# A change to a kernel

A Trainium2 kernel in Tile for eight cores. Each change is traced through the code before it is run; then its result is given, and at the end why.

## The inputs

From the reference program:

~~~python
D_MODEL = 1024
BATCH = 1
SEQ = 512
DEPTH = 1
HEAD_DIM = 64
DSA_HEADS = 8
DSA_LATENT = 128
IDX_HEADS = 8
IDX_DIM = 32
DSA_TOPK_MAX = 256
NSA_HEADS = 8
NSA_KV_HEADS = 2
NSA_GROUP = NSA_HEADS // NSA_KV_HEADS
CMP_LEN = 32
CMP_STRIDE = 16
CMP_HIDDEN = 128
SLC_LEN = 64
SLC_TOPN = 16
WINDOW = 512
FORCE_BONUS = 1e6
Q_BLOCK = 128
D_FF = 4 * D_MODEL
RMS_EPS = 1e-6
NEG_INF = -1e30
WIDTH_A = DSA_HEADS * HEAD_DIM
WIDTH_B = NSA_HEADS * HEAD_DIM
NSA_KV_W = NSA_KV_HEADS * HEAD_DIM
COL_SIZES = (WIDTH_A, DSA_LATENT, IDX_HEADS * IDX_DIM, IDX_DIM, IDX_HEADS,
             WIDTH_B, 6 * NSA_KV_W, 3 * NSA_HEADS, 2 * D_MODEL)
D_IN = WIDTH_A + DSA_LATENT + IDX_HEADS * IDX_DIM + IDX_DIM + IDX_HEADS + WIDTH_B + 6 * NSA_KV_W + 3 * NSA_HEADS + 2 * D_MODEL
kernel_name = "hybrid_dsa_nsa_gated_block"
_drawn_inputs = setup_float32
def setup_float32(seed: int = 0) -> dict:
    key = jax.random.key(0)
    ks = jax.random.split(key, 24)
    f32 = jnp.float32
    L, dh = DEPTH, HEAD_DIM
    def nrm(k, shape, scale):
        return jax.random.normal(k, shape, f32) * scale
    def gain(k, n):
        return 1.0 + 0.05 * jax.random.normal(k, (DEPTH, n), f32)
    return {
        "x": nrm(ks[0], (BATCH, SEQ, D_MODEL), 1.0),
        "g_mix": gain(ks[1], D_MODEL),
        "w_in": nrm(ks[2], (L, D_MODEL, D_IN), D_MODEL ** -0.5),
        "g_q_a": gain(ks[3], dh),
        "g_k_a": gain(ks[4], dh),
        "g_lat_a": gain(ks[5], DSA_LATENT),
        "w_uk_a": nrm(ks[6], (L, DSA_LATENT, dh), DSA_LATENT ** -0.5),
        "w_uv_a": nrm(ks[7], (L, DSA_LATENT, dh), DSA_LATENT ** -0.5),
        "g_q_b": gain(ks[8], dh),
        "g_kc_b": gain(ks[9], dh),
        "g_ks_b": gain(ks[10], dh),
        "g_kw_b": gain(ks[11], dh),
        "pe_cmp_b": nrm(ks[12], (L, CMP_LEN, dh), 0.1),
        "phi_k1_b": nrm(ks[13], (L, CMP_LEN * dh, CMP_HIDDEN), (CMP_LEN * dh) ** -0.5),
        "phi_k2_b": nrm(ks[14], (L, CMP_HIDDEN, dh), CMP_HIDDEN ** -0.5),
        "phi_v1_b": nrm(ks[15], (L, CMP_LEN * dh, CMP_HIDDEN), (CMP_LEN * dh) ** -0.5),
        "phi_v2_b": nrm(ks[16], (L, CMP_HIDDEN, dh), CMP_HIDDEN ** -0.5),
        "w_up_a": nrm(ks[17], (L, WIDTH_A, D_MODEL), WIDTH_A ** -0.5),
        "w_up_b": nrm(ks[18], (L, WIDTH_B, D_MODEL), WIDTH_B ** -0.5),
        "w_out": nrm(ks[19], (L, D_MODEL, D_MODEL), D_MODEL ** -0.5),
        "g_mlp": gain(ks[20], D_MODEL),
        "w_ff1": nrm(ks[21], (L, D_MODEL, D_FF), D_MODEL ** -0.5),
        "w_ff2": nrm(ks[22], (L, D_FF, D_MODEL), D_FF ** -0.5),
    }
def setup_float32(seed=0):
    import zlib
    import numpy as np
    out = dict(_drawn_inputs(seed))
    spreads = {}
    factors = {'g_q_a': 5.941,
     'g_k_a': 7.701,
     'g_lat_a': 3.301,
     'g_q_b': 8.0,
     'g_kc_b': 23.464,
     'g_ks_b': 8.0,
     'g_kw_b': 8.0,
     'pe_cmp_b': 3.113}
    for name, (base, spread) in spreads.items():
        noise = np.random.default_rng([zlib.crc32(name.encode()), seed]).standard_normal(out[name].shape)
        drawn = base * np.exp(spread * noise) if base else spread * noise
        out[name] = __import__('jax').numpy.asarray(drawn.astype(out[name].dtype))
    for name, factor in factors.items():
        out[name] = (out[name] * factor).astype(out[name].dtype)
    return out
def setup_inputs():
    return {k: jnp.asarray(v).astype(jnp.bfloat16) for k, v in setup_float32(0).items()}
~~~

## The kernel

This version passes the check below. Parts that the changes do not touch are left out, as marked.

~~~python
import numpy as np
import ml_dtypes
from contextlib import ExitStack
from concourse import mybir
import concourse.bass as bass
BF = mybir.dt.bfloat16
F16 = mybir.dt.float16
F32 = mybir.dt.float32
ACT = mybir.ActivationFunctionType
ALU = mybir.AluOpType
AX = mybir.AxisListType
NEG = -1e30
EPS = 1e-6
G8 = [list(range(8))]
C8 = ("core_a", "core_b", "hbm")
SYNC = mybir.DependencyInfo(mybir.DependencyClass.Sync, mybir.DependencyReason.DATA)
def input_shard_spec():
    return {
        "w_ff1": (None, None, C8),
        "w_ff2": (None, C8, None),
    }
def _tables():
# ... lines 23 to 31 left out
    U = np.zeros((128, 2, 8, 16))
# ... lines 33 to 54 left out
def kernel(tc, ins, outs):
    nc = tc.nc
    V, A, T, SP, PL = nc.vector, nc.scalar, nc.tensor, nc.sync, nc.gpsimd
# ... lines 58 to 65 left out
    vb_dram = nc.dram_tensor("vb_all", [64, 8, 256], F16)
    va_dram = nc.dram_tensor("va_all", [64, 8, 128], F16)
    with ExitStack() as es:
        P = es.enter_context(tc.sbuf_pool(name="sb", bufs=1))
        W2 = es.enter_context(tc.sbuf_pool(name="w2", bufs=5))
        psA = es.enter_context(tc.psum_pool(name="psA", bufs=2))
        psS = es.enter_context(tc.psum_pool(name="psS", bufs=3))
        psT = es.enter_context(tc.psum_pool(name="psT", bufs=2))
        psO = es.enter_context(tc.psum_pool(name="psO", bufs=1))
        def bank(pool, shape):
            n = int(np.prod(shape[1:]))
            t = pool.tile([128, 512], F32, tag="b", name="ps")
            ap = t[0:shape[0], 0:n]
            if len(shape) == 3:
                ap = ap.rearrange("p (a b) -> p a b", a=shape[1])
            elif len(shape) == 4:
                ap = ap.rearrange("p (a b c) -> p a b c", a=shape[1], b=shape[2])
            return ap
        es2 = ExitStack()
        pe_ = es2.enter_context(tc.sbuf_pool(name="early", bufs=1))
        early = {"xo", "junk", "widx", "wk4", "wkv", "wqb", "hT32", "dg", "kI", "acc"}
        WE = es2.enter_context(tc.sbuf_pool(name="we", bufs=2))
        def sb(name, shape, dt=BF, pool=None):
            return (pool or (pe_ if name in early else P)).tile(shape, dt, name=name)
# ... lines 90 to 92 left out
        A.dma_start(out=ident_t[:], in_=id_d[:, :])
        gm = sb("gm", [16, 128])
        A.dma_start(out=gm[0:8, :], in_=ins["g_mix"].rearrange("o (k p) -> (o k) p", p=128))
        A.dma_start(out=gm[8:16, :], in_=ins["g_mlp"].rearrange("o (k p) -> (o k) p", p=128))
# ... lines 97 to 110 left out
        def load(out, in_, after=None, small=False):
            d = SP.dma_start(out=out, in_=in_)
            if small:
                return
            n = 3 if es2 is not None and "loop" not in keep else 2
            if len(bulk) >= n:
                tc.add_manual_dep(d.ins, bulk[-n].ins.name, SYNC, reason="throttle")
            if after is not None:
                tc.add_manual_dep(d.ins, after.ins.name, SYNC, reason="order")
            bulk.append(d)
# ... lines 121 to 132 left out
        def loads2(after):
# ... lines 134 to 142 left out
            for kv, nm in enumerate("kv"):
                src = ins["phi_%s1_b" % nm][0].rearrange("(l r d) h -> r d l h", l=4, r=8)[bass.ds(pid, 1)].rearrange("o d l h -> (o d) l h")
                load(w1[:, kv], src, small=True)
            load(wc[:], wsrc[:, :, 512:640])
            SP.dma_start(out=wukv[:, 0], in_=ins["w_uk_a"][0])
# ... lines 148 to 152 left out
        def loads3(after):
            load(wgm[:], wsrc[:, :, bass.ds(pid * 256 + 2240, 256)], after)
            srcb = ins["w_up_b"][0].rearrange("(s q d) c -> s d q c", s=2, q=4, d=64)
            for s in range(2):
                load(wup[64 * s:64 * s + 64, 1], srcb[s])
            srca = ins["w_up_a"][0].rearrange("(q p) c -> p q c", q=4)
            for q in range(0, 4, 2):
                load(wup[:, 0, q:q + 2], srca[:, q:q + 2])
# ... lines 161 to 164 left out
        U = cbf[:, 280:536].rearrange("p (m c) -> p m c", m=2)
# ... lines 166 to 177 left out
        KT = sb("KT", [128, 8, 2, 64], F16)
# ... lines 179 to 181 left out
        gall = sb("gall", [128, 8, 2, 64], F16)
        xall = [sb("xall%d" % i, [128, 8, 8, n]) for i, n in enumerate((8, 24, 32))]
        xres = [sb("xres%d" % i, [128, 8, 32], F32) for i in range(2)]
        r2all = sb("r2all", [128, 8, 64], F32)
# ... lines 186 to 188 left out
        yall1 = [sb("yall1%d" % i, [n, 1, 8, 128]) for i, n in enumerate((128, 64, 64))]
        cc = es.enter_context(tc.collective(
            replica_groups=G8,
            shared_outs=[kIall[:], KT[:], zall[:], hall[:], gall[:], xall[0][:], xall[1][:], xall[2][:], xres[0][:], xres[1][:], r2all[:],
                         fall[0][:], fall[1][:], fall1[0][:], fall1[1][:], fall1[2][:], yall[0][:], yall[1][:], yall1[0][:], yall1[1][:], yall1[2][:], vb_dram[:, :, :], va_dram[:, :, :], KTa[:]],
            sems=25))
        sems = iter(cc.sems)
        def gather(dst, src, pat, rearr=False):
            s = next(sems)
            kw = {"rearrange" if rearr else "repeat": pat}
            inc = cc.remote_dma_broadcast_einops(dst, src, remote_sem=s, **kw)
            cc.wait_inc(s, inc, acquire=[dst])
        A2A = "R p S f -> S p R f"
        es.enter_context(tc.manual_schedule())
        nc.scalar.preload_act_table_set("natural_log_exp_and_others")
        epst = sb("epst", [128, 1], F32)
# ... lines 205 to 218 left out
        T.matmul(gps, lhsT=gm[:], rhs=ident[0:16, 0:16], start=True, stop=True)
# ... lines 220 to 226 left out
        V.tensor_tensor(out=Sf, in0=identf[:, 0:64], in1=identf[:, 64:128], op=ALU.add)
        junk = sb("junk", [64, 1024])
        ss = sb("ss", [64, 1], F32)
        A.activation(out=junk[:], in_=xo[:], func=ACT.Square, accum_out=ss[:])
        gT = sb("gT", [128, 16], F32)
        V.tensor_copy(gT[:], gps)
        hT32 = sb("hT32", [128, 8, 64], F32)
        V.tensor_tensor(out=hT32[:], in0=xps, in1=gT[:, 0:8].unsqueeze(2).to_broadcast([128, 8, 64]), op=ALU.mult)
        rr = sb("rr", [64, 1], F32)
        A.activation(out=rr[:], in_=ss[:], func=ACT.Ln, scale=1.0 / 1024, bias=epst[0:64, :])
        A.activation(out=rr[:], in_=rr[:], func=ACT.Exp, scale=-0.5)
        hhi = sb("hhi", [128, 8, 64])
        A.copy(hhi[:], hT32[:])
        dg = sb("dg", [64, 64], F32)
        V.tensor_scalar(out=dg[:], in0=ident[0:64, 0:64], scalar1=rr[:], scalar2=None, op0=ALU.mult)
        wk4 = sb("wk4", [128, 8, 4, 32])
        V.tensor_copy(wk4[:], widx[:, :, 256:288].unsqueeze(2).to_broadcast([128, 8, 4, 32]))
        rps = bank(psA, [128, 64])
        T.matmul(rps, lhsT=onesf[0:64, :], rhs=dg[:], start=True, stop=True)
        R = sb("R", [128, 64], F32)
        hlo = sb("hlo", [128, 8, 64])
        V.tensor_tensor(out=hlo[:], in0=hT32[:], in1=hhi[:], op=ALU.subtract)
# ... lines 249 to 251 left out
        def proj(out, lhs, hs=None):
            hs = hs or (hhi, hlo)
            n = 8 * len(hs)
            i = 0
            for h in hs:
                for k in range(8):
                    T.matmul(out, lhsT=lhs(k), rhs=h[:, k, :], start=(i == 0), stop=(i == n - 1))
                    i += 1
        def proj_tok(out, rhs, hs):
            n = 8 * len(hs)
            i = 0
            for h in hs:
                for k in range(8):
                    T.matmul(out, lhsT=h[:, k, :], rhs=rhs(k), start=(i == 0), stop=(i == n - 1))
                    i += 1
        def rstd(out, ps):
            A.activation(out=out, in_=ps, func=ACT.Ln, bias=epst[:])
            A.activation(out=out, in_=out, func=ACT.Exp, scale=-0.5)
        def sigm(out, e, in_, scale):
            A.activation(out=e, in_=in_, func=ACT.Exp, scale=-scale)
            PL.tensor_scalar(out=e, in0=e, scalar1=1e18, scalar2=None, op0=ALU.min)
            A.activation(out=e, in_=e, func=ACT.Ln, bias=onet[0:e.shape[0], :])
            A.activation(out=out, in_=e, func=ACT.Exp, scale=-1.0)
        kps = bank(psA, [128, 64])
        proj(kps, lambda k: wk4[:, k].rearrange("p a b -> p (a b)"))
        Rb2 = R[:].unsqueeze(1).to_broadcast([128, 2, 64])
        Rb4 = R[:].unsqueeze(1).to_broadcast([128, 4, 64])
        kI = sb("kI", [128, 64], F32)
        V.tensor_tensor(out=kI[:], in0=kps, in1=R[:], op=ALU.mult)
# ... lines 281 to 285 left out
        def warm(n, rhs):
            wb = bank(psT, [128, 512])
            for _ in range(n):
                T.matmul(wb, lhsT=ident, rhs=rhs, start=True, stop=True)
# ... lines 290 to 310 left out
        for pr in range(4):
# ... lines 312 to 323 left out
            rl = WE.tile([128, 512], F32, tag="rl", name="rl")
            for lo, hi in ((0, 512),) if pr < 3 else ((0, 256), (256, 512)):
                A.activation(out=rl[:, lo:hi], in_=lps[:, lo:hi], func=ACT.Relu)
                if pr == 0:
                    V.scalar_tensor_tensor(out=acc[:], in0=rl[:], scalar=wp[:, 0:1], in1=caus0, op0=ALU.mult, op1=ALU.add)
# ... lines 329 to 342 left out
        HR = (hr,)
        qbps = bank(psO, [128, 4, 64])
        def qbproj(ks):
            for k in ks:
                for q in range(4):
                    for h in range(2):
                        c = 256 * h + 64 * q
                        T.matmul(qbps[64 * h:64 * h + 64, q, :], lhsT=wqb[:, k, c:c + 64], rhs=hr[:, k, :],
                                 start=(k + q == 0), stop=(k == 7), skip_group_check=True)
        swp = bank(psA, [128, 2, 64])
        proj(swp[:, 0, :], lambda k: wkv[:, k, 256:384], HR)
        proj(swp[:, 1, :], lambda k: wkv[:, k, 512:640], HR)
        A.activation(out=sqk[:, 1:3], in_=swp, func=ACT.Square)
        qbproj((0, 1, 2, 3))
        sps = bank(psS, [128, 256])
# ... lines 358 to 360 left out
        T.matmul(k2, lhsT=blk64, rhs=sqk[:, 1:3], start=True, stop=True)
# ... lines 362 to 366 left out
        for rd in range(16):
            tkq.append(lambda rd=rd: V.max(out=m8[:, 8 * rd:8 * rd + 8], in_=sps if rd == 0 else wk[:]))
            if rd < 15:
                tkq.append(lambda rd=rd: V.match_replace(out=wk[:], in_to_replace=m8[:, 8 * rd:8 * rd + 8],
                                                         in_values=sps if rd == 0 else wk[:], imm_value=-3e38))
        def tk(n):
            for _ in range(n):
                if tkq:
                    tkq.pop(0)()
# ... lines 376 to 378 left out
        def merge1():
            tps = keep["tps"]
            T.matmul(tps, lhsT=swapf, rhs=m8[:], start=True, stop=True)
            V.tensor_tensor(out=tm[:], in0=m8[:], in1=tps[:, ::-1], op=ALU.max)
        def merge2():
            V.tensor_reduce(out=thr[:], in_=tm[:], axis=AX.X, op=ALU.min)
        def merge3():
            V.tensor_scalar(out=mneg[:], in0=sc[:], scalar1=thr[:], scalar2=NEG, op0=ALU.is_lt, op1=ALU.mult)
            keep["mneg"] = mneg
        rq = {nm: sb("rq" + nm, [128, 4, 64], F32) for nm in "ab"}
        def q1(nm, ps):
            sq = sb("sq" + nm, [128, 4, 64])
            A.activation(out=sq[:], in_=ps, func=ACT.Square)
            return sq
        def q2(nm, sq):
            ps = bank(psT if nm == "b" else psO, [128, 4, 64])
            T.matmul(ps, lhsT=blk64, rhs=sq[:], start=True, stop=True)
            rstd(rq[nm][:], ps)
        def q3(nm, ps):
            for s in range(2):
                sl = slice(64 * s, 64 * s + 64)
                (V if nm == "b" else PL).tensor_tensor(out=qbd[nm][sl, :, s], in0=ps[sl].rearrange("p q (g i) -> p g q i", g=4),
                                in1=rq[nm][sl].rearrange("p q (g i) -> p g q i", g=4), op=ALU.mult)
# ... lines 402 to 406 left out
        sqb = q1("b", qbps)
        vsp = bank(psA, [64, 2, 128])
        def vproj(ks):
            for k in ks:
                T.matmul(vsp, lhsT=hr[:, k, :], rhs=wkv[:, k, 256:768].rearrange("p (a b) -> p a b", b=128)[:, 1::2, :], start=(k == 0), stop=(k == 7))
# ... lines 412 to 425 left out
        def gatesig():
            gep = bank(psT, [128, 4, 24])
            for g in range(4):
                T.matmul(gep[:, g, :], lhsT=Eg[0:64, g, :], rhs=gbs[:], start=True, stop=True)
            gm1 = sb("gm1", [128, 4, 24], F32)
            V.tensor_tensor(out=gm1[:], in0=gep, in1=hm.unsqueeze(1).to_broadcast([128, 4, 24]), op=ALU.mult)
            gs = sb("gs", [128, 4, 3], F32)
            V.tensor_reduce(out=gs[:], in_=gm1[:].rearrange("p g (h m) -> p g m h", m=3), axis=AX.X, op=ALU.add)
            gse = sb("gse", [128, 4, 3], F32)
            sigm(gate[:], gse[:], gs[:], 1.0)
        cmp_ps = bank(psA, [64, 4, 64])
        for j in range(4):
            proj(cmp_ps[:, j, :], lambda k: wkv[:, k, 64 * j:64 * j + 64], HR)
        pep = bank(psT, [64, 4])
        T.matmul(pep, lhsT=pe2[:], rhs=ident[0:4, 0:4], start=True, stop=True)
# ... lines 441 to 443 left out
        def zmm():
            z_ = bank(psA, [128, 126])
            zp, bps = z_[:, 0:124].rearrange("p (a c) -> p a c", a=2), z_[:, 124:126]
            for kv in range(2):
# ... lines 448 to 459 left out
        es2.close()
        late = es.enter_context(tc.sbuf_pool(name="late", bufs=1, reuse_waits="tile"))
        Vt = sb("Vt", [128, 4, 384], F16)
        SP.dma_start(out=Vt[:, :, 128:384], in_=vb_dram[:, :, :].rearrange("(j i) r f -> (i r) j f", j=4))
        qa, qb = qbd["a"], qbd["b"]
        ca = {}
        def lat1():
            wuk2 = sb("wuk2", [128, 2, 64])
            PL.tensor_copy(wuk2[:], wukv[:, 0].unsqueeze(1).to_broadcast([128, 2, 64]))
            cps = bank(psO, [128, 64])
            proj(cps, lambda k: wc[:, k, :], HR)
            pc = sb("pc", [128, 64], F32)
            V.tensor_copy(pc[:], cps)
            sqc = sb("sqc", [128, 64])
            PL.tensor_tensor(out=sqc[:], in0=pc[:], in1=pc[:], op=ALU.mult)
            ca.update(wuk2=wuk2, pc=pc, sqc=sqc)
        def lat2():
            c2 = bank(psO, [128, 64])
            T.matmul(c2, lhsT=ones128, rhs=ca["sqc"][:], start=True, stop=True)
            rc = sb("rc", [128, 64], F32)
            rstd(rc[:], c2)
            ca["rc"] = rc
        def lat2b():
            chi = sb("chi", [128, 64], F16)
            V.scalar_tensor_tensor(out=chi[:], in0=ca["pc"][:], scalar=gvT[:, 0:1], in1=ca["rc"][:], op0=ALU.mult, op1=ALU.mult)
            ca["chi"] = chi
        def lat3():
            kap = bank(psO, [128, 64])
            T.matmul(kap, lhsT=ca["wuk2"][:].rearrange("p a b -> p (a b)"), rhs=ca["chi"][:], start=True, stop=True)
            pka = sb("pka", [128, 64], F32)
            A.copy(pka[:], kap)
            PL.tensor_tensor(out=sqk[:, 0], in0=pka[:], in1=pka[:], op=ALU.mult)
            ca["pka"] = pka
            vap = bank(psA, [64, 128])
            T.matmul(vap, lhsT=ca["chi"][:], rhs=wukv[:, 1].unsqueeze(1).to_broadcast([128, 2, 64]), start=True, stop=True)
            A.copy(Vo[:, 0:128], vap)
            gather(va_dram[:, :, :], Vo[:, 0:128], "R p f -> S p R f")
        def lat4():
            k2a = bank(psO, [128, 64])
            T.matmul(k2a, lhsT=blk64, rhs=sqk[:, 0], start=True, stop=True)
            rstd(rk[:, 0], k2a)
        def lat4b():
            PL.tensor_tensor(out=ca["pka"][:], in0=ca["pka"][:], in1=rk[:, 0], op=ALU.mult)
            PL.tensor_scalar(out=KTao[:], in0=ca["pka"][:], scalar1=kg[:, 0:1], scalar2=None, op0=ALU.mult)
            gather(KTa[:], KTao[:], "R p f -> S p R f")
        def qa1():
            qaps = bank(psA, [128, 4, 64])
            for q in range(4):
                proj(qaps[:, q, :], lambda k: wqa[:, k, 128 * q:128 * q + 128], HR)
            ca["qa"] = sb("qas", [128, 4, 64], F32)
            A.copy(ca["qa"][:], qaps)
            ca["sqa"] = q1("a", qaps)
        def qa2():
            q2("a", ca["sqa"])
        def qa3():
            q3("a", ca["qa"][:])
        keep["loop"] = 1
        oT = sb("oT", [128, 2, 4, 64], F16)
        def qg(b, g):
            return b[:, g].rearrange("p s q i -> p (s q i)")
        def compressed1():
            cs = bank(psT, [128, 4, 32])
            for g in range(4):
                o = cs[:, g, 0:31]
                T.matmul(o, lhsT=qg(qb, g), rhs=keep["kc"][:], start=True, stop=False)
                T.matmul(o, lhsT=Eg[0:64, g, :], rhs=cmask, start=False, stop=True)
            keep["cs"] = cs
        cm, csum, cw = (sb(n, [128, 4], F32) for n in ("cm", "csum", "cw"))
        ce = sb("ce", [128, 4, 31], F32)
        cp = sb("cp", [128, 4, 31], F16)
        def compressed2(between):
            cs = keep["cs"][:, :, 0:31]
            V.tensor_reduce(out=cm[:], in_=cs, axis=AX.X, op=ALU.max, negate=True)
            between()
            V.tensor_tensor(out=ce[:], in0=cs, in1=cm[:].unsqueeze(2).to_broadcast([128, 4, 31]), op=ALU.add)
            A.activation(out=ce[:], in_=ce[:], func=ACT.Exp)
        def compressed2c():
            PL.tensor_tensor(out=cw[:], in0=csum[:], in1=gate[:, :, 0], op=ALU.mult)
            PL.tensor_tensor(out=cw[:], in0=cw[:], in1=rowv, op=ALU.mult)
            PL.tensor_tensor(out=cp[:], in0=ce[:], in1=cw[:].unsqueeze(2).to_broadcast([128, 4, 31]), op=ALU.mult)
        def compressed3():
            ctp = bank(psT, [31, 4, 128])
            for g in range(4):
                T.matmul(ctp[:, g], lhsT=cp[:, g], rhs=ident, start=True, stop=True)
            return ctp
        def compressed4(Ob):
            T.matmul(Ob, lhsT=keep["vc"][:].rearrange("p a b -> p (a b)"), rhs=cpt[:], start=False, stop=True, skip_group_check=True)
        def scores(q, mi, g, s, stop, first=True):
            s3 = s.rearrange("p (i r) -> p i r", r=8)
            k = KT[:, :, mi - 1, 0:16 * (g + 1)] if mi else KTa[:, :, 0:16 * (g + 1)]
            T.matmul(s, lhsT=U[:, min(mi, 1)], rhs=Tpos[:, 384 - 128 * g:512], start=first, stop=False, skip_group_check=True)
            T.matmul(s3, lhsT=qg(q, g), rhs=k.rearrange("p r i -> p i r"), start=False, stop=stop, skip_group_check=True)
        def soft1(s, g, W2=W2):
            n = 128 * (g + 1)
            nm = W2.tile([128, 1], F32, tag="nm", name="nm")
            V.tensor_reduce(out=nm[:], in_=s, axis=AX.X, op=ALU.max, negate=True)
            pt = W2.tile([128, 512], F16, tag="pt", name="pt")
            sm = W2.tile([128, 1], F32, tag="sm", name="sm")
            A.activation(out=pt[:, 0:n], in_=s, func=ACT.Exp, bias=nm[:], accum_out=sm[:])
            return pt, sm
        def soft2(sm, g, gidx, W2=W2):
            rs = W2.tile([128, 1], F32, tag="rs", name="rs")
            V.reciprocal(rs[:], sm[:])
            dw = W2.tile([128, 128], F16, tag="dw", name="dw")
            if gidx is None:
                V.tensor_scalar(out=dw[:], in0=ident, scalar1=rs[:], scalar2=None, op0=ALU.mult)
            else:
                PL.tensor_scalar(out=dw[:], in0=ident, scalar1=rs[:], scalar2=gate[:, g, gidx:gidx + 1], op0=ALU.mult, op1=ALU.mult)
            return dw
        def transp(pt, dw, g, PT, eng, pool=psT):
            tp = bank(pool, [128, g + 1, 128])
            for j in range(g + 1):
                T.matmul(tp[:, j], lhsT=pt[:, 128 * j:128 * j + 128], rhs=dw[:], start=True, stop=True)
            if eng:
                eng(PT[:, 0:g + 1, g, :], tp)
            return tp
# ... lines 576 to 580 left out
        def step_tr(v, eng):
            mi, g, pt, sm, dw = ub[v]
            if v in half:
                eng(PTs[mi][:, 0:g + 1, g, :], half[v])
            else:
                half[v] = transp(pt, dw, g, PTs[mi], eng)
        def step_dw(v):
            mi, g, pt, sm, _ = ub[v]
            ub[v] = (mi, g, pt, sm, soft2(sm, g, mi))
        def step_pv(mi):
            if mi == 1:
                keep["Ob"] = bank(psO, [128, 4, 128])
            O = keep["Ob"]
            for j in range(4):
                T.matmul(O[:, j:4], lhsT=Vt[:, j, 128 * mi:128 * mi + 128], rhs=PTs[mi][:, j, j:4, :],
                         start=(mi == 1 and j == 0), stop=(j == 3), skip_group_check=True)
        nxt = {}
        def issue(u):
            mi, g = units[u]
            nxt[u] = bank(psS, [128, 128 * (g + 1)])
            scores(qb, mi, g, nxt[u], True)
# ... lines 602 to 621 left out
        def dsa_scores(g, pool):
            s = bank(pool, [128, 128 * (g + 1)])
            scores(qa, 0, g, s, False)
            keep["ts"][g] = s
        W4 = es.enter_context(tc.sbuf_pool(name="w4", bufs=4))
        st = {}
        def dsa_soft1(g):
            st[g] = soft1(keep["ts"][g], g, W4)
        def dsa_mask(g):
            sel = keep["mneg"]
            n = 128 * (g + 1)
            for half in range(2):
                lo, hi = 256 * half, min(256 * half + 256, n)
                if hi > lo:
                    T.matmul(keep["ts"][g][:, lo:hi], lhsT=Eh[:, half, g, :], rhs=sel[:, 0:hi - lo],
                             start=False, stop=(hi == n), skip_group_check=True)
        def dsa_tr(g, dws, eng, pool):
            transp(st[g][0], dws[g], g, PTs[0], eng, pool)
        def pv(O, g, gg):
            for j in range(g + 1):
                T.matmul(O[:, gg], lhsT=Vt[:, j, 0:128], rhs=PTs[0][:, j, g, :], start=(j == 0), stop=(j == g), skip_group_check=True)
        def heads(O, g0, cps_):
            for s in range(2):
                sl = slice(64 * s, 64 * s + 64)
                cps_[s](oT[sl, 0, :, 16 * g0:16 * g0 + 32].rearrange("p q (g i) -> p g q i", g=2),
                        O[sl, :, 64 * s:64 * s + 64].rearrange("p g (q i) -> p g q i", q=4))
        def out_heads(m, O, cps_):
            for s in range(2):
                sl = slice(64 * s, 64 * s + 64)
                cps_[s](oT[sl, m].rearrange("p q (g i) -> p g q i", g=4),
                        O[sl, :, 64 * s:64 * s + 64].rearrange("p g (q i) -> p g q i", q=4))
        z, zz = (sb(n, [128, 124], F32) for n in ("z", "zz"))
        ge = sb("ge", [128, 2, 62], F16)
        def za():
            zp = bank(psA, [128, 124])
            for r in range(8):
                T.matmul(zp, lhsT=ident, rhs=zall[:, r, :], start=(r == 0), stop=(r == 7))
            A.copy(z[:], zp)
            A.activation(out=zz[:], in_=zp, func=ACT.Square)
            PL.tensor_scalar(out=zz[:], in0=zz[:], scalar1=0.044715, scalar2=1.0, op0=ALU.mult, op1=ALU.add)
            PL.tensor_tensor(out=zz[:], in0=zz[:], in1=z[:], op=ALU.mult)
        def zb():
            A.activation(out=zz[:], in_=zz[:], func=ACT.Exp, scale=-2 * 0.7978845608028654)
            PL.tensor_scalar(out=zz[:], in0=zz[:], scalar1=1e18, scalar2=None, op0=ALU.min)
        def zc():
            A.activation(out=zz[:], in_=zz[:], func=ACT.Ln, bias=onet[:])
            A.activation(out=zz[:], in_=zz[:], func=ACT.Exp, scale=-1.0)
            PL.tensor_tensor(out=ge[:].rearrange("p a b -> p (a b)"), in0=zz[:], in1=z[:], op=ALU.mult)
        pkc = sb("pkc", [128, 31], F32)
        sqkc = sb("sqkc", [128, 31])
        def kc1():
            kv_ = bank(psT, [128, 159])
            kcp, vcp = kv_[:, 0:31], kv_[0:31, 31:159].rearrange("p (a b) -> p a b", a=2)
            for s in range(2):
                T.matmul(kcp[64 * s:64 * s + 64], lhsT=w2[:, 0], rhs=ge[:, 0, 31 * s:31 * s + 31], start=True, stop=True)
            for s in range(2):
                T.matmul(vcp[:, s], lhsT=ge[:, 1, 31 * s:31 * s + 31], rhs=w2[:, 1], start=True, stop=True)
            keep["kvc"] = kcp, vcp
        def kc1a():
            kcp, vcp = keep["kvc"]
            A.copy(pkc[:], kcp)
            A.activation(out=sqkc[:], in_=pkc[:], func=ACT.Square)
            vc = sb("vc", [31, 2, 64], F16)
            A.copy(vc[:], vcp)
            keep["vc"] = vc
        def kc2():
            kt_ = bank(psT, [128, 256])
            kp, keep["tps"] = kt_[:, 0:31], kt_[:, 128:256]
            T.matmul(kp, lhsT=blk64, rhs=sqkc[:], start=True, stop=True)
            keep["kp"] = kp
        def kc2a():
            kp = keep["kp"]
            rkc = sb("rkc", [128, 31], F32)
            rstd(rkc[:], kp)
            keep["rkc"] = rkc
        def table():
            nc.scalar.preload_act_table_set("exp_and_others")
        def kc3():
            rkc = keep["rkc"]
            kch = sb("kch", [128, 31], F16)
            PL.tensor_tensor(out=rkc[:], in0=pkc[:], in1=rkc[:], op=ALU.mult)
            PL.tensor_scalar(out=kch[:], in0=rkc[:], scalar1=kg[:, 3:4], scalar2=None, op0=ALU.mult)
            keep["kc"] = kch
        sg = sb("sg", [128, 8, 2, 64], F16)
        gps_ = []
        def gates(lo):
            for n in range(lo, lo + 4):
                e, k = n // 8, n % 8
                if k == 0:
                    gps_.append(bank(psA, [128, 8, 64]))
                T.matmul(gps_[e], lhsT=wgm[:, k, 128 * e:128 * e + 128], rhs=hall[:, :, k, :], start=(k == 0), stop=(k == 7))
        def tanh(e):
            A.activation(out=sg[:, :, e, :], in_=gps_[e], func=ACT.Tanh, scale=0.5)
        def g4(n):
            return lambda: gates(4 * n)
        keep["ts"] = {}
        def ds(g):
            return lambda: dsa_scores(g, psS)
        attend_b([[gatesig, zmm, 1, lat1], [lat2, lambda: warm(4, wc[:].rearrange("p k c -> p (k c)")[:, 0:512]), 1], [lat2b, lat3, za, 1], [lat4, zb, qa1, 1], [lat4b, zc, qa2, lambda: issue(7), g4(0), g4(1), kc1, 1],
                  [qa3, kc1a, kc2, 1], [table, g4(2), 2], [31]])
        step_dw(7)
        merge1()
        merge2()
        merge3()
        kc3()
        dsa_scores(3, psS)
        step_tr(5, A.copy)
        dsa_scores(2, psS)
        step_tr(6, A.copy)
        dsa_mask(3)
        dsa_mask(2)
        b10 = bank(psS, [128, 384])
        keep["ts"].update({1: b10[:, 0:256], 0: b10[:, 256:384]})
        scores(qa, 0, 1, keep["ts"][1], False)
        scores(qa, 0, 0, keep["ts"][0], False, False)
        dsa_mask(1)
        dsa_mask(0)
        dsa_soft1(3)
        compressed1()
        step_tr(7, None)
        gates(12)
        dsa_soft1(2)
        dsa_soft1(1)
        rss, dws = {}, {}
        def dsa_r(g):
            rss[g] = W4.tile([128, 1], F32, tag="rs", name="rs")
            V.reciprocal(rss[g][:], st[g][1][:])
        def dsa_d(g):
            dws[g] = W4.tile([128, 128], F16, tag="dw", name="dw")
            V.tensor_scalar(out=dws[g][:], in0=ident, scalar1=rss[g][:], scalar2=None, op0=ALU.mult)
        compressed2(lambda: dsa_r(3))
        dsa_soft1(0)
        dsa_r(2)
        dsa_d(3)
        dsa_d(2)
        step_tr(7, A.copy)
        dsa_tr(3, dws, A.copy, psS)
        V.tensor_reduce(out=csum[:], in_=ce[:], axis=AX.X, op=ALU.add)
        dsa_r(1)
        V.reciprocal(csum[:], csum[:])
        compressed2c()
        dsa_d(1)
        dsa_r(0)
        dsa_d(0)
        tanh(0)
        dsa_tr(2, dws, V.tensor_copy, psS)
        step_pv(2)
        SP.dma_start(out=Vt[:, :, 0:128], in_=va_dram[:, :, :].rearrange("(j i) r f -> (i r) j f", j=4))
        keep["late"] = 1
        wout = sb("wout", [128, 8, 1024], pool=late)
        for k in range(0, 8, 2):
            load(wout[:, k:k + 2], ins["w_out"][0].rearrange("(k p) c -> p k c", p=128)[:, k:k + 2])
        wf1 = sb("wf1", [128, 8, 512], pool=late)
        for k in range(0, 8, 4):
            load(wf1[:, k:k + 4], ins["w_ff1"][0].rearrange("(k p) c -> p k c", p=128)[:, k:k + 4])
        wf2 = sb("wf2", [128, 4, 1024], pool=late)
        load(wf2[:, 0:2], ins["w_ff2"][0].rearrange("(k p) c -> p k c", p=128)[:, 0:2])
        def up(ps, j, lo, hi):
            for cb in range(lo, hi):
                for q in range(4):
                    T.matmul(ps[:, cb - lo, :], lhsT=wup[:, j, q, 128 * cb:128 * cb + 128], rhs=oT[:, j, q, :], start=(q == 0), stop=(q == 3))
        gatesT = gall[:].rearrange("p (j r) e i -> p j (r e) i", j=2)
        mb = sb("mb", [128, 8, 64], F16, pool=late)
        ma = sb("ma", [128, 8, 64], F16, pool=late)
        mo = sb("mo", [128, 8, 64])
        Ob = keep["Ob"]
        Oa = [bank(psA, [128, 2, 128]) for _ in range(2)]
        cpt = sb("cpt", [31, 4, 128], F16)
        dsa_tr(1, dws, V.tensor_copy, psS)
        dsa_tr(0, dws, A.copy, psT)
        tanh(1)
        gather(gall[:].rearrange("p r e i -> p r (e i)"), sg[:].rearrange("p r e i -> p r (e i)"), A2A, rearr=True)
        pv(Oa[1], 3, 1)
        ctp = compressed3()
        pv(Oa[1], 2, 0)
        A.copy(cpt[:], ctp)
        heads(Oa[1], 2, (V.tensor_copy, V.tensor_copy))
        for g in (1, 0):
            pv(Oa[0], g, g)
        heads(Oa[0], 0, (V.tensor_copy, A.copy))
        compressed4(Ob)
        out_heads(1, Ob, (A.copy, A.copy))
        upa = [bank(psS, [128, 4, 64]) for _ in range(2)]
        for h in range(2):
            up(upa[h], 0, 4 * h, 4 * h + 4)
            V.scalar_tensor_tensor(out=ma[:, 4 * h:4 * h + 4], in0=gatesT[:, 0, 4 * h:4 * h + 4], scalar=1.0, in1=upa[h], op0=ALU.add, op1=ALU.mult)
        upb = [bank(psO, [128, 4, 64]), bank(psT, [128, 4, 64])]
        for h in range(2):
            up(upb[h], 1, 4 * h, 4 * h + 4)
        def mrg(n, c):
            cs_ = slice(2 * c, 2 * c + 2)
            if n == 0:
                V.scalar_tensor_tensor(out=mb[:, cs_], in0=gatesT[:, 1, cs_], scalar=1.0, in1=upb[c // 2][:, 2 * c % 4:2 * c % 4 + 2], op0=ALU.add, op1=ALU.mult)
            else:
                V.tensor_tensor(out=mo[:, cs_], in0=ma[:, cs_], in1=mb[:, cs_], op=ALU.add)
        for n, c in ((0, 0), (0, 1), (1, 0), (0, 2), (1, 1), (0, 3), (1, 2), (1, 3)):
            mrg(n, c)
        for k in range(3):
            V.tensor_scalar(out=wf1[:, k], in0=wf1[:, k], scalar1=gT[:, 8 + k:9 + k], scalar2=None, op0=ALU.mult)
        op = bank(psS, [128, 8, 64])
        for k0 in (0, 2, 4, 6):
            for ob in range(8):
                for k in range(k0, k0 + 2):
                    T.matmul(op[:, ob, :], lhsT=wout[:, k, 128 * ob:128 * ob + 128], rhs=mo[:, k, :], start=(k + ob == 0), stop=(k == 7), skip_group_check=True)
        for k in (3, 4, 5):
            A.activation(out=wf1[:, k], in_=wf1[:, k], func=ACT.Copy, scale=gT[:, 8 + k:9 + k])
        xq = ((0, 8), (8, 32), (32, 64))
        xb = [sb("xb%d" % i, [128, 8, hi - lo], pool=late) for i, (lo, hi) in enumerate(xq)]
        x1 = sb("x1", [128, 2, 8, 32], F32, pool=late)
        x1sq = sb("x1sq", [128, 8, 64], pool=late)
        for i, (lo, hi) in enumerate(xq):
            xd = V.scalar_tensor_tensor(out=xb[i][:], in0=op[:, :, lo:hi], scalar=0.5, in1=xT[:, :, lo:hi], op0=ALU.mult, op1=ALU.add)
            A.activation(out=x1sq[:, :, lo:hi], in_=xb[i][:], func=ACT.Square)
        for k in (6, 7):
            V.tensor_scalar(out=wf1[:, k], in0=wf1[:, k], scalar1=gT[:, 8 + k:9 + k], scalar2=None, op0=ALU.mult)
        load(wf2[:, 2:4], ins["w_ff2"][0].rearrange("(k p) c -> p k c", p=128)[:, 2:4], xd)
        for i in range(2):
            gather(xall[i][:], xb[i][:], "R p k f -> S p R k f")
        gather(xall[2][:], xb[2][:], "R p k f -> S p R k f")
        warm(4, wout[:, 0, 0:512])
        r2o = sb("r2o", [128, 64], F32)
        uT = [sb("uT%d" % th, [128, 4, 256], pool=late) for th in range(2)]
        WU = es.enter_context(tc.sbuf_pool(name="wu", bufs=6))
        def ff1(i, f):
            lo, hi = xq[i]
            n, th = hi - lo, lo // 32
            fp = bank(psA, [128, 8, n])
            for k in range(8):
                T.matmul(fp, lhsT=wf1[:, k, 128 * f:128 * f + 128], rhs=xall[i][:, :, k, :], start=(k == 0), stop=(k == 7))
            c = 8 * (lo % 32)
            dst = uT[th][:, f, c:c + 8 * n].rearrange("p (b a) -> p a b", a=8)
            ur = WU.tile([128, 8, 32], F32, tag="ur", name="ur")[:, :, 0:n]
            A.activation(out=ur, in_=fp, func=ACT.Relu)
            if i < 2 and f % 2 == 0:
                V.tensor_tensor(out=dst, in0=ur, in1=ur, op=ALU.mult)
            else:
                A.activation(out=dst, in_=ur, func=ACT.Square)
        fo = [sb("fo%d" % th, [128, 8, 256], pool=late) for th in range(2)]
        def ff2(th, lo, hi, between=None):
            n = hi - lo
            m = 256 // n
            for d2 in range(8 // m):
                dp = bank(psS, [128, m, n])
                for f in range(4):
                    for e in range(m):
                        d = m * d2 + e
                        T.matmul(dp[:, e], lhsT=wf2[:, f, 128 * d:128 * d + 128], rhs=uT[th][:, f, lo:hi],
                                 start=(f + e == 0), stop=(f == 3), skip_group_check=True)
                if d2 == 0 and between:
                    between()
                i0 = 32 * th + lo // 8
                V.tensor_tensor(out=fo[th][:, m * d2:m * d2 + m, lo:hi].rearrange("p e (i r) -> p e i r", r=8),
                                in0=dp.rearrange("p e (i r) -> p e i r", r=8),
                                in1=r2all[:, :, i0:i0 + n // 8].rearrange("p r i -> p i r").unsqueeze(1).to_broadcast([128, m, n // 8, 8]), op=ALU.mult)
        x1t = {}
        def residual(th, lo, hi):
            m = min(128, hi - lo)
            n = (hi - lo) // m
            ps = bank(psO, [m, n, 128])
            for j in range(n):
                T.transpose(ps[:, j], xn[th][:].rearrange("p a b -> p (a b)")[:, lo + m * j:lo + m * j + m], identf)
            t = sb("x1t%d%d" % (th, lo), [m, n, 128], F32, pool=late)
            A.copy(t[:], ps)
            x1t[th, lo] = t
        def finish(th, lo, hi, src, dstall):
            m = min(128, hi - lo)
            n = (hi - lo) // m
            yp = bank(psT, [m, n, 128])
            for e in range(n):
                for r in range(8):
                    T.matmul(yp[:, e], lhsT=src[:, r, m * e:m * e + m], rhs=ident, start=(r == 0), stop=(r == 7))
            y = sb("y%d%d" % (th, lo), [m, n, 128])
            V.tensor_tensor(out=y[:], in0=yp, in1=x1t[th, lo][:], op=ALU.add)
            gather(dstall, y[:], "R p j f -> S p j R f")
            for e in range(n):
                row = 256 * th + lo + m * e
                SP.dma_start(out=outs[0][0][row:row + m, :], in_=dstall[:, e].rearrange("p a b -> p (a b)"))
        def finish0(lo, hi, src, dstall):
            m = hi - lo
            t = sb("t%d" % lo, [128, m], F32, pool=late)
            V.tensor_reduce(out=t[:], in_=src[:].rearrange("p r i -> p i r"), axis=AX.X, op=ALU.add)
            V.tensor_tensor(out=t[:], in0=t[:], in1=xn[0][:].rearrange("p a b -> p (a b)")[:, lo:hi], op=ALU.add)
            return t
        def finish0b(lo, hi, t, dstall):
            m = hi - lo
            yp = bank(psT, [m, 128])
            T.transpose(yp, t[:], identf)
            y = sb("y%d%d" % (0, lo), [m, 1, 128])
            V.tensor_copy(y[:, 0], yp)
            gather(dstall, y[:], "R p j f -> S p j R f")
            SP.dma_start(out=outs[0][0][lo:hi, :], in_=dstall[:, 0].rearrange("p a b -> p (a b)"))
        xn = [sb("xn%d" % th, [128, 32, 8], F32, pool=late) for th in range(2)]
        pcs = ((0, 128), (128, 192), (192, 256))
        for i in range(2):
            for f in range(4):
                ff1(i, f)
                if i + f == 0:
                    s1p = bank(psT, [128, 64])
                    for k in range(8):
                        T.matmul(s1p, lhsT=ones128, rhs=x1sq[:, k, :], start=(k == 0), stop=(k == 7))
                    V.tensor_scalar(out=r2o[:], in0=s1p, scalar1=0.125, scalar2=EPS, op0=ALU.mult, op1=ALU.add)
                    V.reciprocal(r2o[:], r2o[:])
                    gather(r2all[:], r2o[:], "R p f -> S p R f")
                    for h in range(2):
                        ts_ = slice(32 * h, 32 * h + 32)
                        V.scalar_tensor_tensor(out=x1[:, h], in0=op[:, :, ts_], scalar=0.5, in1=xT[:, :, ts_], op0=ALU.mult, op1=ALU.add)
                        gather(xres[h][:], x1[:, h], A2A, rearr=True)
        for h in range(2):
            PL.tensor_copy(xn[h][:], xres[h][:].rearrange("p a b -> p b a"))
        def ff2g(j):
            ff2(0, 128 * j, 128 * j + 128)
            gather(fall[j][:], fo[0][:, :, 128 * j:128 * j + 128], A2A, rearr=True)
        ff1(2, 0)
        ff2g(0)
        for f in range(1, 4):
            ff1(2, f)
        t0 = finish0(0, 128, fall[0], None)
        ff2g(1)
        finish0b(0, 128, t0, yall[0][:])
        for j, (lo, hi) in enumerate(pcs):
            ff2(1, lo, hi)
            gather(fall1[j][:], fo[1][:, :, lo:hi], A2A, rearr=True)
            if j == 0:
                residual(1, lo, hi)
            if j == 1:
                residual(0, 128, 256)
                finish(0, 128, 256, fall[1], yall[1][:])
        for j, (lo, hi) in enumerate(pcs):
            if j:
                residual(1, lo, hi)
            finish(1, lo, hi, fall1[j], yall1[j][:])
~~~

## The check

Each version is built for the chip and then run in the instruction-level simulator with its race detector on. The run must end, and the outputs must be finite and agree with the reference within bounds. A version can fail by a data race, a semaphore race, a deadlock, NaN or inf, wrong values, a read of memory that it has not written, or a refusal by the build. The simulator fills memory that was never written with NaN and refuses most reads of bytes that still belong to an earlier tile. Tile gives a tile its slot at its first write; tiles of one tag take their slots in the order in which the code first writes them, while other ready work may be reordered; a deadlock over slots is found when the kernel is built.

## Change 1, to the kernel above

~~~diff
--- before.py
+++ after.py
@@ -841,18 +841,20 @@
         warm(4, wout[:, 0, 0:512])
         r2o = sb("r2o", [128, 64], F32)
         uT = [sb("uT%d" % th, [128, 4, 256], pool=late) for th in range(2)]
-        WU = es.enter_context(tc.sbuf_pool(name="wu", bufs=6))
-        def ff1(i, f):
+        WU = es.enter_context(tc.sbuf_pool(name="wu", bufs=3))
+        def ff1(i, f0, f1, vec=False):
             lo, hi = xq[i]
-            n, th = hi - lo, lo // 32
-            fp = bank(psA, [128, 8, n])
-            for k in range(8):
-                T.matmul(fp, lhsT=wf1[:, k, 128 * f:128 * f + 128], rhs=xall[i][:, :, k, :], start=(k == 0), stop=(k == 7))
+            n, th, m = hi - lo, lo // 32, f1 - f0
+            fp = bank(psA, [128, m, 8 * n])
+            for f in range(f0, f1):
+                for k in range(8):
+                    T.matmul(fp[:, f - f0].rearrange("p (r t) -> p r t", r=8), lhsT=wf1[:, k, 128 * f:128 * f + 128], rhs=xall[i][:, :, k, :],
+                             start=(f == f0 and k == 0), stop=(k == 7), skip_group_check=True)
             c = 8 * (lo % 32)
-            dst = uT[th][:, f, c:c + 8 * n].rearrange("p (b a) -> p a b", a=8)
-            ur = WU.tile([128, 8, 32], F32, tag="ur", name="ur")[:, :, 0:n]
-            A.activation(out=ur, in_=fp, func=ACT.Relu)
-            if i < 2 and f % 2 == 0:
+            dst = uT[th][:, f0:f1, c:c + 8 * n].rearrange("p f (b a) -> p f a b", a=8)
+            ur = WU.tile([128, 512], F32, tag="ur", name="ur")[:, 0:8 * n * m].rearrange("p (f a b) -> p f a b", f=m, a=8)
+            A.activation(out=ur.rearrange("p f a b -> p (f a b)"), in_=fp.rearrange("p f c -> p (f c)"), func=ACT.Relu)
+            if vec:
                 V.tensor_tensor(out=dst, in0=ur, in1=ur, op=ALU.mult)
             else:
                 A.activation(out=dst, in_=ur, func=ACT.Square)
@@ -912,10 +914,9 @@
             SP.dma_start(out=outs[0][0][lo:hi, :], in_=dstall[:, 0].rearrange("p a b -> p (a b)"))
         xn = [sb("xn%d" % th, [128, 32, 8], F32, pool=late) for th in range(2)]
         pcs = ((0, 128), (128, 192), (192, 256))
-        for i in range(2):
-            for f in range(4):
-                ff1(i, f)
-                if i + f == 0:
+        for i, f0, f1, vec in ((0, 0, 4, True), (1, 0, 2, False), (1, 2, 4, True)):
+                ff1(i, f0, f1, vec)
+                if i == 0:
                     s1p = bank(psT, [128, 64])
                     for k in range(8):
                         T.matmul(s1p, lhsT=ones128, rhs=x1sq[:, k, :], start=(k == 0), stop=(k == 7))
@@ -931,10 +932,9 @@
         def ff2g(j):
             ff2(0, 128 * j, 128 * j + 128)
             gather(fall[j][:], fo[0][:, :, 128 * j:128 * j + 128], A2A, rearr=True)
-        ff1(2, 0)
+        ff1(2, 0, 2)
         ff2g(0)
-        for f in range(1, 4):
-            ff1(2, f)
+        ff1(2, 2, 4)
         t0 = finish0(0, 128, fall[0], None)
         ff2g(1)
         finish0b(0, 128, t0, yall[0][:])
~~~

### Trace

1. The diff, hunk by hunk.
 - Pool `wu`: `bufs=6` becomes 3, and tag `ur` becomes `[128, 512]` F32 instead of `[128, 8, 32]` F32.
 - `ff1(i, f0, f1, vec)`: one psA bank holds `m = f1 - f0` blocks of `8 * n` columns. One start flag serves the bank. One Relu, then one square on V or A, write `uT[th][:, f0:f1, ...]`.
 - Loop: twelve calls become five, namely (0,0,4,V), (1,0,2,A), (1,2,4,V), then (2,0,2,A) and (2,2,4,A). The guard `i + f == 0` becomes `i == 0`.
 - Around `ff2g(0)`: `ff1(2, 0)` becomes `ff1(2, 0, 2)`, and the loop over f 1..3 becomes `ff1(2, 2, 4)`.

2. Does each group fit one bank? `xq = ((0, 8), (8, 32), (32, 64))` gives n = 8, 24, 32.
 - Call (0,0,4): m = 4, 8n = 64, 256 columns.
 - Calls (1,·): m = 2, 8n = 192, 384 columns.
 - Calls (2,·): m = 2, 8n = 256, 512 columns, exactly 2 KiB.
 `bank` allocates `[128, 512]` F32 and slices `t[0:shape[0], 0:n]`, so all five stay inside. Each single matmul writes 64, 192 or 256 columns.

3. Do the shapes of the matmul agree? `fp[:, f - f0]` is `[128, 8n]`, and `rearrange("p (r t) -> p r t", r=8)` makes it `[128, 8, n]`. The moving operand `xall[i][:, :, k, :]` is `[128, 8, n]` from a tile `[128, 8, 8, n]`. The stationary slice `wf1[:, k, 128 * f:128 * f + 128]` reaches column 512 at f = 3, the width of `wf1`. Shapes close.

4. Does the shared bank accumulate correctly with one start? Call (1,2,4), by hand:
 - f = 2, k = 0: start is true. By the Trainium skill's PSUM page, this clears the written bits of the whole bank on the quadrants written (all four, as M = 128), then columns 0..191 are overwritten and their bits set.
 - f = 2, k = 1..7: bits set, so these add.
 - f = 3, k = 0: start is false. Columns 192..383 have clear bits, so it overwrites.
 - f = 3, k = 1..7: these add.
 No second start lands in the bank, so no partial sum is lost. For (0,0,4) the same holds over four blocks: f = 1, 2, 3 write columns 64, 128 and 192 onward, each first write finding clear bits. `stop=(k == 7)` appears once per block; the page gives `last_mm` no observable effect, and `skip_group_check=True` is set. What an earlier tile left in the bank is covered by the first start.

5. Is the element order kept from PSUM to `uT`? The Relu flattens both sides: `fp` as (f, c), `ur` as (f a b) with a = 8 and b = n inferred. So flat column f·8n + r·n + t becomes ur[f, a=r, b=t]. The destination `uT[th][:, f0:f1, c:c + 8 * n].rearrange("p f (b a) -> p f a b", a=8)` places [f, a, b] at column c + 8b + a, that is c + 8t + r. The removed code put row r, token t at that same column for one f. The consumer in `ff2` reads columns as `(i r)` with r = 8 and multiplies by `r2all` permuted to (i r), which matches.

6. Is every byte of `uT` written before `ff2`?
 - Call (0,0,4): th = 0, c = 0, columns 0..63, f 0..3.
 - Calls (1,0,2) and (1,2,4): lo = 8, th = 8//32 = 0, c = 64, columns 64..255, f 0..1 then 2..3.
 - Calls (2,·): lo = 32, th = 1, c = 0, columns 0..255, f 0..1 then 2..3.
 `ff2(0, 0, 128)` reads `uT[0]` f 0..3; all three writers precede it in code. `ff2(1, ...)` comes after `ff1(2, 2, 4)`. Complete, with no unwritten column.

7. Are the new operands legal? V `tensor_tensor` takes `ur` twice, SBUF F32, with partition plus three free dims, and writes BF to SBUF with steps 256, 1, 8.
 - The kept `ff2` multiply already gives VectorE operands with partition plus (e, i, r), including a permuted output, so the rank fits the instruction.
 - The two inputs start at the same partition, so the VectorE page's different-quadrant condition does not arise.
 - A's square has the same rank; `heads` has A.copy write `p g q i`.
 - Relu reads one PSUM bank of at most 512 values and writes SBUF. GpSimd is not involved.

8. Does the smaller `wu` pool fit and drain? Space: 6 × 1024 = 6144 bytes before; 3 × 2048 = 6144 bytes after, no growth. Slots: five tiles on three slots.
 - The fourth, ur of (2,0,2), needs the first, last read by V's square in (0,0,4).
 - The fifth needs the second, last read by A's own earlier square.
 - V's square of (0,0,4) depends only on A's Relu of that call, issued before. No cycle.
 Only columns `0:8*n*m` of each tile are read, and the Relu writes exactly that slice.

9. Do the psA banks rotate? There are two slots and five `fp` tiles.
 - The third, (1,2,4), waits for the Relu of (0,0,4), which waits only for earlier matmuls.
 - The fourth waits for the Relu of (1,0,2).
 - The first two take over from the `Oa` tiles, whose readers in `heads` precede.
 Each Relu reads after all blocks of its own tile are written, since it spans the whole tile; Tile derives that wait. PE writes the next group in the other bank, so no same-bank conflict is formed.

10. Does the guard run its body once? `i == 0` is true only for the first triple. So `s1p`, `r2o`, the `r2all` gather and both `xres` gathers are issued once each, and the `sems` iterator is consumed in the same number and order as before. The body now follows four blocks of i = 0 rather than one.
 - On V, the new square (0,0,4) stands before the `r2o` ops. It needs `xall[0]` from all cores, and that gather is sent by each core before its `ff1`.
 - `r2all` is first consumed in `ff2`, later on every core. No core waits for a message that itself waits on that core.

11. Order around `ff2g(0)`: PE now does two f blocks of `xall[2]` before it. `gather(xall[2][:], ...)` is issued before any `ff1`, so the wait there depends on no later message. The loop variable `f` no longer exists after the loop, and no printed later line uses it outside its own `for`. The left-out lines (including `attend_b`) run earlier and do not call `ff1`.

12. Weighing. No fault followed from any step. The riskiest new access is the first matmul of the second and later blocks, issued with start false into a shared bank; `start=(f == f0 and k == 0)` closes it, because that single clear leaves later columns to be overwritten. The reordering of V's squares forms no cycle. The forecast is that the version ends with the same values and passes.

Verdict before the run: it passes the check (chance of passing: 93 in 100).

### Result

The version passed the check.

## Why change 1 passed

A near version was refused by the build:

~~~text
AssertionError: scalar_tensor_tensor: in0 and in1 cannot both be in PSUM; an instruction reads at most one non-scalar input from PSUM (copy one to SBUF first)
~~~

From that version to this one:

~~~diff
--- before.py
+++ after.py
@@ -853,10 +853,9 @@
             c = 8 * (lo % 32)
             dst = uT[th][:, f0:f1, c:c + 8 * n].rearrange("p f (b a) -> p f a b", a=8)
-            src = fp.rearrange("p f (a b) -> p f a b", a=8)
             ur = WU.tile([128, 512], F32, tag="ur", name="ur")[:, 0:8 * n * m].rearrange("p (f a b) -> p f a b", f=m, a=8)
+            A.activation(out=ur.rearrange("p f a b -> p (f a b)"), in_=fp.rearrange("p f c -> p (f c)"), func=ACT.Relu)
             if vec:
-                V.scalar_tensor_tensor(out=dst, in0=src, scalar=0.0, in1=src, op0=ALU.max, op1=ALU.mult)
+                V.tensor_tensor(out=dst, in0=ur, in1=ur, op=ALU.mult)
             else:
-                A.activation(out=ur.rearrange("p f a b -> p (f a b)"), in_=fp.rearrange("p f c -> p (f c)"), func=ACT.Relu)
                 A.activation(out=dst, in_=ur, func=ACT.Square)
         fo = [sb("fo%d" % th, [128, 8, 256], pool=late) for th in range(2)]
~~~

The place where this change could most easily have broken is the VectorE square when `vec` is true. The passing version keeps `A.activation(out=ur..., in_=fp..., func=ACT.Relu)` for every call, so the bank `fp` is read once by ScalarE into SBUF. `V.tensor_tensor(out=dst, in0=ur, in1=ur, op=ALU.mult)` then takes both inputs from SBUF.

The near version skipped ScalarE's Relu for `vec`, took the maximum with 0.0 on VectorE instead, and gave VectorE `in0=src` and `in1=src`, both views of `fp` in PSUM. The build refused it: "in0 and in1 cannot both be in PSUM". The rule comes from the message. The Trainium skill's PSUM page agrees, and adds that a VectorE instruction given two PSUM tensor inputs reads the second as zeros with no error. On a chip that is not run here.

The other risk is one bank shared by 2 or 4 blocks. `start=(f == f0 and k == 0)` sets the flag on the bank's first matmul only, so later blocks meet clear bits, overwrite, then add; the PSUM page states that rule. The near version's message says nothing about it. The widest call fills 2 × 256 = 512 columns, exactly one bank.

The trace in hindsight. The forecast was right. Step 7 decided the operand question: it notes that the square takes `ur` twice from SBUF, though it does not state the limit of one PSUM tensor input. Step 4 closes the shared bank and step 5 the element order. Recounted: 256, 384 and 512 columns per bank, 6144 bytes in `wu` before and after, five `ur` tiles on three slots.

One detail of step 7 is false: the kept `ff2` multiply has no permuted output. Its output keeps the order (e, i, r), and the permuted operand is the input `in1`, the view of `r2all`. The removed `ff1` did give VectorE a permuted output, `"p (b a) -> p a b"`. The rank argument does not depend on this.

The pass settles, for the build and the simulator together, the doubts over rank, single start and slot reuse; it settles nothing about the chip. Step 11 mentions left-out lines without resting the verdict on them.

To carry over. When blocks are fused and a VectorE op squares the result, check that its two tensor inputs are not both in PSUM, and, where two accumulation groups are open at once in the shared bank on the same quadrants, that no matmul after the first there sets start.
